# A change to a kernel

A Trainium2 kernel in raw Bass. Each change is traced through the code before it is run; then its result is given, and at the end why.

## The inputs

From the reference program:

~~~python
D_MODEL = 1024
BATCH = 1
SEQ = 256
DEPTH = 2
HEAD_DIM = 64
DIL_PATTERNS = ((128, 1), (512, 4), (2048, 16))
DIL_HEADS = 4
N_DIL_SUB = DIL_HEADS * len(DIL_PATTERNS)
DIL_QKV = N_DIL_SUB * HEAD_DIM
DIL_OUT = DIL_HEADS * HEAD_DIM
DIL_BLOCK = 64
WIN_HALF = 128
WIN_BLOCK = 128
WIN_Q = D_MODEL
WIN_Q_HEADS = WIN_Q // HEAD_DIM
WIN_KV_HEADS = 4
WIN_KV = WIN_KV_HEADS * HEAD_DIM
N_BRANCH = 2
SPLITS = (DIL_QKV, 2 * DIL_QKV, 3 * DIL_QKV,
          3 * DIL_QKV + WIN_Q, 3 * DIL_QKV + WIN_Q + WIN_KV, 3 * DIL_QKV + WIN_Q + 2 * WIN_KV)
IN_COLS = 3 * DIL_QKV + WIN_Q + 2 * WIN_KV + N_BRANCH * D_MODEL
N_EXPERTS = 16
CAPACITY_FACTOR = 2
D_EXPERT = 1024
RMS_EPS = 1e-6
NEG_INF = -1e30
N_MIXERS = 2
EPS = 1e-6
MEM_LEN = 256
MIX_WIDTH = D_MODEL
MEM_HEADS = 4
MEM_HEAD_DIM = 64
MEM_WIDTH = MEM_HEADS * MEM_HEAD_DIM
SEQ_WIDTH = MIX_WIDTH - MEM_WIDTH
A_HEAD_DIM = 64
A_HEADS = SEQ_WIDTH // A_HEAD_DIM
A_KV_RANK = 256
IDX_HEADS = 8
IDX_DIM = 64
Q_BLOCK = 128
def setup_inputs(seed=0):
    out = dict(first_inputs(seed))
    for name, value in second_inputs(seed + 1).items():
        if name != "x":
            out[name + "_2"] = value
    return out
def setup_inputs(seed=0):
    import zlib
    import numpy as np
    out = dict(_drawn_inputs(seed))
    spreads = {}
    factors = {'mem_norm_2': 8.0,
     'ffn_norm_2': 8.0,
     'a_kv_norm_2': 2.77,
     'b_conv_b_2': 9.134,
     'peer_u_2': 2.906,
     'b_d_skip_2': 3.565,
     'b_out_norm_2': 4.943}
    for name, (base, spread) in spreads.items():
        noise = np.random.default_rng([zlib.crc32(name.encode()), seed]).standard_normal(out[name].shape)
        drawn = base * np.exp(spread * noise) if base else spread * noise
        out[name] = __import__('jax').numpy.asarray(drawn.astype(out[name].dtype))
    for name, factor in factors.items():
        out[name] = (out[name] * factor).astype(out[name].dtype)
    return out
~~~

## The kernel

This version passes the check below. Parts that the changes do not touch are left out, as marked.

~~~python
from contextlib import ExitStack
import concourse.bass as bass
from concourse import mybir
F32 = mybir.dt.float32
U32 = mybir.dt.uint32
ALU = mybir.AluOpType
ACT = mybir.ActivationFunctionType
AX_X = mybir.AxisListType.X
P = 128
NEG = -1.0e30
LOW = -3.0e38
PF = {}
PR = {}
CO = {}
def _layout():
    at = 0
# ... lines 17 to 22 left out
    at = 0
    for name, n in (("final", 1024), ("final2", 1024), ("ffn20", 1024), ("ffn21", 1024), ("kvn", 256),
                    ("sink0", 16), ("sink1", 16), ("dtb", 12), ("alog", 12), ("dskip", 12)):
        PR[name] = (at, at + n)
        at += n
# ... lines 28 to 34 stand in the diff
_layout()
class Marks(dict):
# ... lines 37 to 43 left out
    def put(self, name, sem, value):
        assert self.counting != (name in self), name
        assert self.counting or self[name][1] == value, name
        self[name] = (sem, value)
# ... lines 48 to 53 left out
class Lane:
    def __init__(self, e, done, at, in_order):
        self.e, self.done, self.at, self.n, self.in_order, self.met = e, done, at, 0, in_order, {}
    def wait_ge(self, sem, value):
        if value > self.met.get(id(sem), 0):
            self.met[id(sem)] = value
            self.e.wait_ge(sem, value)
    def did(self, inst, *names):
        inst.then_inc(self.done, 1)
        self.n += 1
        for name in names:
            self.at.put(name, self.done, self.n)
        if self.in_order:
            self.wait_ge(self.done, self.n)
    def land(self, inst, sem, count, name=None):
        inst.then_inc(sem, 16)
        count[id(sem)] = count.get(id(sem), 0) + 16
        if name:
            self.at.put(name, sem, count[id(sem)])
# ... lines 73 to 75 left out
    def take(self, name):
        k = self.order.pop(0)
        before, self.held[k] = self.held.get(k), name
        self.order.append(k)
        return k, before
# ... lines 81 to 84 left out
def program(nc, I, out):
    ctx = ExitStack()
    with ctx:
        def sb(name, shape, dt=F32):
# ... lines 89 to 91 left out
        Y = sb("Y", [P, 2, 1024])
        HT = sb("HT", [P, 8, 256])
        wbuf = sb("wbuf", [P, 7, 4096])
        co = sb("co", [P, CO["all"][1]])
        pf = sb("pf", [P, PF["all"][1]])
        X = sb("X", [P, 2, 1024])
# ... lines 98 to 107 left out
        rows_landed = [sem(f"rows_landed{k}") for k in range(8)]
# ... lines 109 to 114 left out
        at = Marks()
        place, shape, in_spare = {}, {}, {}
        def C(name):
            return co[:, CO[name][0]:CO[name][1]]
        ident = C("ident")
# ... lines 120 to 127 left out
        def ps(job):
            return PS[place[job]]
        def two(a, n=None):
            return a.rearrange("p (k t) -> p k t", k=2)
        def arv(a, b, pat=None, **k):
            v = ar[:, a:b]
            return v if pat is None else v.rearrange(pat, **k)
        def drain(steps):
            for _ in steps:
                pass
# ... lines 138 to 143 left out
        def half_of(v, i, h):
            return v[:, i, 512 * h:512 * h + 512]
# ... lines 146 to 308 left out
                               "to": range(4), "nb": 4, "pair": hp, "i": i, "ni": tiles, "pv": pv if last else [],
# ... lines 310 to 341 left out
        QT = arv(0, 4096, "p (c t) -> p c t", c=16)
        KS = [arv(a, a + 256, "p (i n) -> p i n", i=2) for a in (4096, 7936)]
# ... lines 344 to 350 stand in the diff
        EQ = arv(5376, 5888)
        R2 = arv(5888, 6144)
# ... lines 353 to 359 left out
        I12 = arv(6528, 6592, "p (s h n) -> p s h n", s=2, h=2)
# ... lines 361 to 373 left out
        bQM = cbuf[:, 0, 0:256].rearrange("p (c t) -> p c t", c=2)
# ... lines 375 to 380 stand in the diff
        def expert_rows(name, k):
            if name not in in_spare:
                return wtile(name)[:, k, :]
            for piece in spare[in_spare[name]]:
                n = piece.shape[1] // 1024
# ... lines 386 to 391 left out
        def sync_program(S):
            count, tiles = {}, Ring(7)
            def load_parts(name, src, nk, n):
                k, before = tiles.take(name)
                if before:
                    S.wait_ge(*at[f"{before}.used"])
# ... lines 398 to 403 left out
            def table(name, src, n, k, before):
                if before:
                    S.wait_ge(*at[f"{before}.used"])
# ... lines 407 to 509 left out
            for j in range(2):
                load(f"p0.wq{j}", I["peer_w_q_2"][0], 512 * j, 8, 512)
            S.wait_ge(*at["ma.pv5"])
            S.wait_ge(*at["fin.x1"])
            for l in range(2):
                S.land(S.e.dma_start(KS[l], I["sk"][l]), landed[f"keys{l}"], count, f"keys{l}")
            row("row.ffn20", "ffn20")
# ... lines 517 to 523 stand in the diff
            S.wait_ge(*at["p0.y1"])
            row("row.ffn21", "ffn21")
            W = I["b_w_in_2"][0]
            for i in range(2):
                load(f"b{i}.w0", W, 2048, 8, 268)
# ... lines 529 to 537 left out
            S.wait_ge(*at["p1y1"])
# ... lines 539 to 545 left out
        def tensor_program(T):
            banks = Ring(8)
            def take(job, keep=False):
                k, before = banks.take(job)
                if before:
                    T.wait_ge(*at[f"{before}.out"])
                place[job] = k
                if keep:
                    banks.keep(k)
                return PS[k]
            def release(job):
                banks.release(place[job])
            def mm(o, pairs):
                for n, (l, r) in enumerate(pairs):
                    m = T.e.matmul(o, l, r, start=(n == 0), stop=(n == len(pairs) - 1))
                return m
# ... lines 562 to 648 left out
            def raw(p, i, k, before, src=X):
                T.wait_ge(*at[before])
# ... lines 651 to 654 left out
            def two_unscaled(p, jobs, v, rhs, *names):
# ... lines 656 to 664 left out
                T.wait_ge(*at[f"{p}.dg"])
# ... lines 666 to 725 left out
            def mixer(l):
# ... lines 727 to 730 left out
                drain(project(l, jobs[:10]))
# ... lines 732 to 736 left out
                drain(side)
# ... lines 738 to 742 left out
                drain(side)
# ... lines 744 to 773 left out
            def experts(l, extra):
# ... lines 775 to 815 left out
                def places():
                    T.wait_ge(*at[p + "pg"])
# ... lines 818 to 824 left out
                def wide(jobs, name, lhs, halves):
                    for job in jobs:
                        take(job)
                    for c in range(8):
# ... lines 829 to 831 left out
                        for n in range(2):
                            for k in range(4):
                                v = expert_rows(f"{name}.w{c}", k)
                                m = T.e.matmul(ps(jobs[n])[32 * k:32 * k + 32, :], lhs(c, k),
                                               v[:, 512 * n:512 * n + 512], start=(c == 0), stop=(c == 7),
                                               tile_position=(0, 32 * k))
# ... lines 838 to 872 left out
                drain(extra)
            given = {}
            def out_product(half, i, chunks, keep=False):
                job = f"ma.r{half}{i}"
                v = tile(f"ma.wo{half}")
                if job not in given:
                    given[job] = [keep]
                    take(job, keep)
                todo = [c for c in chunks if c not in given[job][1:]]
                for c in todo:
                    T.wait_ge(*at["mm.o.out" if c > 5 else f"ma.os{c // 2}.out"])
                    m = T.e.matmul(ps(job)[:, :], aOT[:, c, 128 * i:128 * i + 128], v[:, c, :],
                                   start=(len(given[job]) == 1), stop=(len(given[job]) == 8))
                    given[job].append(c)
                if todo and len(given[job]) == 9:
                    T.did(m, job, *([f"ma.wo{half}.used"] if i else []))
                    if given[job][0]:
                        release(job)
            def mix_a():
                for i, k in HALVES:
                    raw("ma", i, k, f"fin.y{i}{k}", Y)
                two_unscaled("ma", ("ma.iq0", "ma.iq2"), tile("ma.w2"), HT, "ma.w2.used")
# ... lines 895 to 961 left out
                for n, _ in enumerate(attend("ma", with_bufs(a_units(), tb_a, pb_a), 2)):
# ... lines 963 to 965 left out
                    if n == 7:
# ... lines 967 to 972 stand in the diff
                        T.wait_ge(*at[f"p0.t{i}{k}.out"])
                    chunks_tile(f"p0.w{j}{i}", i, tile(f"p0.wq{j}"), 0, 4)
                out_product(0, 0, (6, 7, 0, 1, 2, 3, 4, 5))
                out_product(1, 0, (6, 7, 0, 1))
                raw("p0", 0, 0, "ma.r00.out")
                out_product(1, 0, (2, 3, 4, 5))
                out_product(0, 1, (6, 7))
                raw("p0", 0, 1, "ma.r10.out")
# ... lines 981 to 991 stand in the diff
                        chunks_tile("p0.w10", 0, tile("p0.wq1"), 0, 4)
                    if n in (4, 6):
                        j = n // 6
                        for k in range(2):
                            T.wait_ge(*at[f"p0.t1{k}.out"])
                        chunks_tile(f"p0.w{j}1", 1, tile(f"p0.wq{j}"), 0, 4, f"p0.wq{j}.used")
# ... lines 998 to 1001 left out
            def route(l, i, q):
                p = f"rt{l}{i}{q}"
                T.wait_ge(*at[f"keys{l}"])
                for name in ([f"p1{i}.q{q}.out"] if l else [f"p0.q{4 * q}.out", f"p0.q{4 * q + 2}.out"] if q > 1 else
                             [f"p0.w{q}{i}.out"]):
                    T.wait_ge(*at[name])
                b = take(p)
# ... lines 1009 to 1016 stand in the diff
                    for k in range(min(4, n - c)):
                        m = tr(b[:, 128 * k:128 * k + 128], src[:, 128 * (c + k):128 * (c + k) + 128])
                    T.did(m, f"{p}.t{c}")
            def chunks_tile(job, i, v, c0, n, *names):
                b = take(job)
                for k in range(n):
                    m = mm(b[:, 128 * k:128 * k + 128],
                           [(v[:, c, c0 + 128 * k:c0 + 128 * k + 128], HT[:, c, 128 * i:128 * i + 128]) for c in range(8)])
                T.did(m, job, *names)
            def mix_b(i):
# ... lines 1027 to 1035 left out
                v = tile(p + "w0")
# ... lines 1037 to 1063 left out
                drain(memory_steps)
# ... lines 1065 to 1119 left out
            def prep_tile(i):
# ... lines 1121 to 1132 left out
                    yield
                yield from route(1, i, 0)
# ... lines 1135 to 1142 stand in the diff
                    nxt = route(l, i, q + 1) if q < 3 else iter(()) if after is None else route(l, after, 0)
                    routed[0] = q == 3 and after is None
                    if (l, i, q) == (0, 0, 0):
                        nxt = second_head(nxt)
# ... lines 1147 to 1162 stand in the diff
                for n in range(2):
                    release(f"acc{l}{i}.{n}")
# ... lines 1165 to 1177 left out
        def vector_program(V):
            def copy(o, i, *names):
                V.did(V.e.tensor_copy(o, i), *names)
            def tt(o, a, b, op, *names):
                V.did(V.e.tensor_tensor(o, a, b, op), *names)
            def ts(o, i, s1, s2, op0, op1, *names):
                if op1 is None:
                    V.did(V.e.tensor_scalar(o, i, s1, None, op0), *names)
                else:
                    V.did(V.e.tensor_scalar(o, i, s1, s2, op0, op1), *names)
            def stt(o, i, s, i1, op0, op1, *names):
                V.did(V.e.scalar_tensor_tensor(out=o, in0=i, scalar=s, in1=i1, op0=op0, op1=op1), *names)
# ... lines 1190 to 1264 left out
            def attend(p, units, lag, nt, after=None):
                for k in range(len(units) + lag + 1):
                    yield
                    if k < len(units):
# ... lines 1269 to 1273 left out
                        for gi, g in enumerate(u["soft"]):
                            for n, (bi, c0, w, tab, col0) in enumerate(g["parts"]):
# ... lines 1276 to 1281 left out
                                dst = u["tb"][:, col0:col0 + w]
                                if len(tab.shape) == 3:
                                    src, dst = two(src), two(dst)
# ... lines 1285 to 1300 left out
                    if 0 <= j < len(units):
                        u, nb = units[j], len(units[j]["blk"])
                        for c in range(0, nb, 4):
                            if (j + c // 4) % 2 == 0:
                                job, m = f"{p}.t{j}.{c}", min(4, nb - c)
                                V.wait_ge(*at[job])
                                if u["before"] >= 0:
                                    V.wait_ge(*at[f"{p}.pv{u['before']}"])
# ... lines 1309 to 1316 left out
            def residual(p, nxt, gname):
                V.wait_ge(*at[nxt + ".wr"])
# ... lines 1319 to 1343 left out
            def mixer(l):
                p = f"m{l}."
                jobs = mixer_jobs()
                drain(projected(l, jobs[:10]))
# ... lines 1348 to 1359 left out
                drain(side)
# ... lines 1361 to 1370 left out
                drain(side)
# ... lines 1372 to 1400 left out
            def experts(l, extra):
# ... lines 1402 to 1481 left out
                drain(extra)
# ... lines 1483 to 1499 left out
            def mix_a():
# ... lines 1501 to 1540 left out
                drain(side)
                V.wait_ge(*at["mm.o"])
# ... lines 1543 to 1548 left out
                drain(attend("ma", with_bufs(a_units(), tb_a, pb_a), 2, 3, heads_m))
            def prep_both():
                def add(half, i):
                    V.wait_ge(*at[f"ma.r{half}{i}"])
                    x = half_of(X, i, half)
                    tt(x, x, ps(f"ma.r{half}{i}")[:, :], ALU.add, f"ma.r{half}{i}.out")
                add(0, 0)
                gained_part("p0", "ffn20", 0, 0)
                add(1, 0)
                mean_a("p0", 0)
                mean_b("p0", 0)
                gained_part("p0", "ffn20", 0, 1)
                scaled("p0", 0)
# ... lines 1562 to 1573 stand in the diff
                tt(Y[:, i, :], Y[:, i, :], gb, ALU.mult, f"p0.y{i}")
            def head_gates(h):
                gi, total = GA[:, 0, 16 * h:16 * h + 16], small(16 + h, 1)
# ... lines 1577 to 1590 stand in the diff
                p = "rt000"
                for c in (2 * h, 2 * h + 1):
# ... lines 1593 to 1595 left out
                tt(CA[:, h].rearrange("p (a b) -> p a b", a=16), TS[:, 2 * h, :].unsqueeze(2).to_broadcast([P, 16, 16]),
                   TS[:, 2 * h + 1, :].unsqueeze(1).to_broadcast([P, 16, 16]), ALU.add)
                top16(BS[:, h, :], PO[:, h, :], CA[:, h, :], R2[:, 0:256])
                ts(GA[:, 0, 16 * h:16 * h + 16], BS[:, h, :], BS[:, h, 0:1], None, ALU.subtract, None, f"rt000.gi{h}")
                yield
                ts(PQ[:, 0, h], PO[:, h], 4, None, ALU.logical_shift_right, None)
                ts(PQ[:, 1, h], PO[:, h], 15, None, ALU.bitwise_and, None)
                copy(PQF[:, :, h], PQ[:, :, h])
                io = C("iota")[:, 0:16].unsqueeze(1).to_broadcast([P, 16, 16])
                e3 = EQ[:, 256 * h:256 * h + 256].rearrange("p (k a) -> p k a", k=16)
                for n in range(2):
# ... lines 1607 to 1614 stand in the diff
                    if n == 6:
                        gate_row(1)
                    if n - 1 in (12, 24):
                        c = LATER[n - 1]
                        evac(f"p0.q{c}", QT[:, c:c + 2, :])
# ... lines 1620 to 1633 left out
            def turn_tile(p, i, gname, n):
                for c in range(0, n, 4):
# ... lines 1636 to 1638 left out
                    tt(HT[:, c:c + m, 128 * i:128 * i + 128],
                       ps(job)[:, 0:128 * m].rearrange("p (k t) -> p k t", k=m),
                       pf[:, g0:g0 + m].unsqueeze(2).to_broadcast([P, m, 128]), ALU.mult, job + ".out")
            def norm_tile(p, i, gname):
# ... lines 1643 to 1646 left out
                yield
                turn_tile(p, i, gname, 8)
# ... lines 1649 to 1657 stand in the diff
                    V.wait_ge(*at[f"{p}x{c // 4 * 4}.out"])
                    w = [pf[:, k0 + 10 * k + c:k0 + 10 * k + c + 1] for k in range(4)]
                    ts(bXC[:, c, :], bXR[:, c, 0:128], w[0], gain("convb", c), ALU.mult, ALU.add)
                    for k in range(1, 4):
                        stt(bXC[:, c, :], bXR[:, c, k:k + 128], w[k], bXC[:, c, :], ALU.mult, ALU.add,
                            *([p + "conv"] if (c, k) == (9, 3) else []))
            def mix_b(i):
# ... lines 1665 to 1701 left out
                drain(memory_steps)
# ... lines 1703 to 1763 left out
            def top16(v, ix, src, scratch):
                V.did(V.e.max(v[:, 0:8], src))
                V.did(V.e.max_index(ix[:, 0:8], v[:, 0:8], src))
                V.did(V.e.match_replace(scratch, v[:, 0:8], src, LOW))
                V.did(V.e.max(v[:, 8:16], scratch))
                V.did(V.e.max_index(ix[:, 8:16], v[:, 8:16], scratch))
            def gates_of(p, gi):
                total = small(16, 2)
# ... lines 1772 to 1778 stand in the diff
                yield
                V.wait_ge(*at[p + ".out"])
                for c in range(4):
                    top16(TS[:, c, :], TIU[:, c, :], SS[:, c, :], R2[:, 0:128])
                    yield
                copy(TIF, TIU, p + ".ss")
                t4 = TS.rearrange("p (h i) n -> p h i n", i=2)
                tt(CA.rearrange("p h (a b) -> p h a b", a=16), t4[:, :, 0, :].unsqueeze(3).to_broadcast([P, 2, 16, 16]),
                   t4[:, :, 1, :].unsqueeze(2).to_broadcast([P, 2, 16, 16]), ALU.add)
                yield
                for h in range(2):
                    top16(BS[:, h, :], PO[:, h, :], CA[:, h, :], R2[:, 0:256])
                    yield
                gi = GA[:, i, 32 * q:32 * q + 32].rearrange("p (h n) -> p h n", h=2)
                tt(gi, BS, BS[:, :, 0:1].to_broadcast([P, 2, 16]), ALU.subtract, p + ".gi")
                ts(PQ[:, 0], PO, 4, None, ALU.logical_shift_right, None)
                ts(PQ[:, 1], PO, 15, None, ALU.bitwise_and, None)
                copy(PQF, PQ)
                yield
                f4 = TIF.rearrange("p (h i) n -> p h i n", i=2)
                io = C("iota")[:, 0:16].unsqueeze(1).unsqueeze(1).to_broadcast([P, 2, 16, 16])
                e4 = EQ.rearrange("p (h k a) -> p h k a", h=2, k=16)
                for n in range(2):
                    tt(e4, PQF[:, n].unsqueeze(3).to_broadcast([P, 2, 16, 16]), io, ALU.is_equal)
                    tt(e4, e4, f4[:, :, n, :].unsqueeze(2).to_broadcast([P, 2, 16, 16]), ALU.mult)
# ... lines 1804 to 1812 stand in the diff
                p = f"p1{i}"
                yield from norm_tile(p, i, "ffn21")
                V.wait_ge(*at["row.ffn21"])
                tt(Y[:, i, :], Y[:, i, :], gb, ALU.mult, f"p1y{i}")
                for _ in range(8):
                    yield
# ... lines 1819 to 1826 stand in the diff
                    if (l, i, q) == (0, 0, 0):
# ... lines 1828 to 1838 stand in the diff
                    drain(nxt)
                drain(side)
            def final_last():
                Yh, m = [half_of(Y, 1, h) for h in range(2)], small(426, 1)
                collect(1, 1)
                V.wait_ge(*at["row.final2"])
                for h in range(2):
                    tt(Yh[h], half_of(X, 1, h), gb[:, 512 * h:512 * h + 512], ALU.mult, f"f1.g{h}")
# ... lines 1847 to 1880 left out
        def scalar_program(A):
            count = {}
            def copy(o, i, *names):
                A.did(A.e.copy(o, i), *names)
            def act(o, i, f, *names, **kw):
                A.did(A.e.activation(o, i, f, **kw), *names)
# ... lines 1887 to 1932 left out
            def attend(p, units, lag, nt, after=None):
                for k in range(len(units) + lag + 1):
                    yield
                    if k < len(units):
# ... lines 1937 to 1940 left out
                        for gi, g in enumerate(u["soft"]):
                            a0, n = g["cols"]
                            bi, c0, _, tab, _ = g["parts"][0]
# ... lines 1944 to 1951 left out
                    if 0 <= j < len(units):
                        u, nb = units[j], len(units[j]["blk"])
                        for c in range(0, nb, 4):
                            if (j + c // 4) % 2:
                                job, m = f"{p}.t{j}.{c}", min(4, nb - c)
                                A.wait_ge(*at[job])
                                if u["before"] >= 0:
                                    A.wait_ge(*at[f"{p}.pv{u['before']}"])
# ... lines 1960 to 1967 left out
            def mixer(l):
# ... lines 1969 to 1975 left out
                drain(projected(l, jobs[:10]))
# ... lines 1977 to 1982 left out
                drain(side)
# ... lines 1984 to 1990 left out
                drain(attend(f"m{l}.win", with_bufs(win_units(l), tb_win, pb_win), 2, 3, heads_b))
# ... lines 1992 to 2018 left out
            def experts(l, extra):
# ... lines 2020 to 2053 left out
                drain(extra)
# ... lines 2055 to 2107 left out
            def prep_both():
                for half in range(2):
                    A.wait_ge(*at[f"ma.r{half}0.out"])
                    square("p0", 0, half)
                scaled("p0", 0)
                queries(0, 0)
# ... lines 2114 to 2126 stand in the diff
                act(gi, gi, ACT.Exp, f"rt000.ge{h}")
            def second_head(nxt):
# ... lines 2129 to 2134 stand in the diff
                    yield
                yield from nxt
            def queries(j, i):
                A.wait_ge(*at[f"p0.w{j}{i}"])
                copy(QT[:, 4 * j:4 * j + 4, 128 * i:128 * i + 128],
                     ps(f"p0.w{j}{i}")[:, :].rearrange("p (k t) -> p k t", k=4), f"p0.w{j}{i}.out")
            def later_queries():
                for n in range(26):
# ... lines 2143 to 2146 left out
                    if n - 1 in (8, 18):
                        c = LATER[n - 1]
                        evac(f"p0.q{c}", QT[:, c:c + 2, :])
                    yield
            def square_row(p, src, junk):
                act(junk, src, ACT.Square, f"{p}.sq", accum_out=small(424, 1))
            def root_row(p):
# ... lines 2154 to 2159 stand in the diff
                root_row(p)
                yield
                A.wait_ge(*at[f"{p}.r"])
                act(Y[:, i, :], X[:, i, :], ACT.Copy, f"{p}.y", scale=small(425, 1))
                yield
            def mix_b(i):
# ... lines 2166 to 2197 left out
                drain(memory_steps)
# ... lines 2199 to 2206 left out
                for c, m in ((0, 4), (4, 2)):
                    A.wait_ge(*at[f"{p}xs{c}"])
# ... lines 2209 to 2237 left out
            def route(l, i, q):
                p = f"rt{l}{i}{q}"
                yield
                A.wait_ge(*at[p])
                before = {(0, 0, 0): None, (0, 1, 0): "rt003", (1, 0, 0): "rt013", (1, 1, 0): "rt103"}.get(
                    (l, i, q), f"rt{l}{i}{q - 1}")
                if before:
                    A.wait_ge(*at[before + ".ss"])
                scores = ps(p)[:, :].rearrange("p (k n) -> p k n", k=4)
                if l:
                    copy(SS, scores, p + ".out")
                else:
                    A.wait_ge(*at[f"p0.r{i}"])
                    act(SS, scores, ACT.Copy, p + ".out", scale=rstd2[:, i:i + 1])
                for _ in range(8):
                    yield
                gi = GA[:, i, 32 * q:32 * q + 32].rearrange("p (h n) -> p h n", h=2)
                A.wait_ge(*at[p + ".gi"])
                act(gi, gi, ACT.Exp, p + ".ge")
                for _ in range(4):
                    yield
            routed = [True]
            def prep_tile(i):
# ... lines 2261 to 2270 left out
                    yield
                yield from route(1, i, 0)
# ... lines 2273 to 2278 stand in the diff
                    if (l, i, q) == (0, 0, 0):
# ... lines 2280 to 2306 stand in the diff
                A.wait_ge(*at["f1.g1"])
# ... lines 2308 to 2313 stand in the diff
                root_row(f"f{i}")
# ... lines 2315 to 2329 left out
        def pool_program(G):
            count, rows = {}, Ring(8)
# ... lines 2332 to 2334 left out
                G.did(G.e.tensor_tensor(dst, src, C("nhalf")[:, 0:src.shape[1]], ALU.pow), root)
# ... lines 2336 to 2338 left out
            def gather(l, i):
                for j in range(128):
                    if (l, i) == (0, 0) and j in (0, 16):
                        G.wait_ge(*at[f"rt000.ix{j // 16}"])
                    elif j % 32 == 0:
                        G.wait_ge(*at[f"rt{l}{i}{j // 32}.ix"])
                    name = f"g{l}{i}.{j}"
                    k, before = rows.take(name)
                    G.wait_ge(*at[f"{before}.used"])
                    place[name] = k
                    G.land(G.e.indirect_dma_start(
                        out=rows_of(name), out_offset=None, in_=I["puv"],
                        in_offset=bass.IndirectOffsetOnAxis(ap=IX[:, i, j:j + 1], axis=0)), rows_landed[k], count, name)
                    if (l, i, j) == (0, 0, 0):
                        power("p0.ms1", "p0.r1", rstd2[:, 1:2], rstd2[:, 1:2])
            G.wait_ge(*at["consts"])
            for l in range(2):
                powers(f"m{l}")
# ... lines 2357 to 2383 left out
        at.counting = False
        block = ctx.enter_context(nc.Block())
        @block.sync
        def _(e):
            sync_program(Lane(e, None, at, False))
        @block.gpsimd
        def _(e):
            pool_program(Lane(e, pool_done, at, True))
        @block.scalar
        def _(e):
            scalar_program(Lane(e, scalar_done, at, True))
        @block.vector
        def _(e):
            vector_program(Lane(e, vector_done, at, True))
        @block.tensor
        def _(e):
            tensor_program(Lane(e, tensor_done, at, False))
def _constants():
# ... lines 2402 to 2408 left out
    sd, sw = slopes(12), slopes(16)
# ... lines 2410 to 2430 left out
    def put(name, a):
        co[:, CO[name][0]:CO[name][1]] = a
    q = np.arange(128)[None, :]
    put("ident", p == q)
    put("uinc", p <= q)
    put("ustr", p < q)
    put("ones", 1.0)
    k = np.arange(256)[None, :]
    put("causal", np.concatenate([np.where(k <= p + 128 * i, 0.0, NEG) for i in range(2)], axis=1))
# ... lines 2440 to 2445 stand in the diff
    g = {k: np.asarray(v) for k, v in inputs.items()}
    a = {k: np.ascontiguousarray(g[k]) for k in (
# ... lines 2448 to 2456 left out
        return np.concatenate(parts, axis=1)
# ... lines 2458 to 2508 left out
~~~

## The check

Each version is built for the chip and then run in the instruction-level simulator with its race detector on. The run must end, and the outputs must be finite and agree with the reference within bounds. A version can fail by a data race, a semaphore race, a deadlock, NaN or inf, wrong values, a read of memory that it has not written, or a refusal by the build. The simulator fills memory that was never written with NaN and refuses most reads of bytes that still belong to an earlier tile.

## Change 1, to the kernel above

~~~diff
--- before.py
+++ after.py
@@ -28,7 +28,7 @@
     PR["all"] = (0, at)
     at = 0
     for name, n in (("ident", 128), ("uinc", 128), ("ustr", 128), ("ones", 128), ("causal", 512), ("mt", 128),
-                    ("iota", 32), ("nhalf", 2)):
+                    ("iota", 32), ("nhalf", 2), ("quad", 32)):
         CO[name] = (at, at + n)
         at += n
     CO["all"] = (0, at)
@@ -344,7 +344,8 @@
         GA = arv(6656, 6912, "p (i n) -> p i n", i=2)
         IX = arU[:, 6912:7168].rearrange("p (i n) -> p i n", i=2)
         DT = arv(7168, 7424, "p (i n) -> p i n", i=2)
-        DG = arv(7424, 7936, "p (k n) -> p k n", k=4)
+        DG = arv(7424, 7552, "p (k n) -> p k n", k=4)
+        GP = arv(7552, 7808, "p (i n) -> p i n", i=2)
         JK = arv(14336, 15360)
         SS = arv(4352, 4864, "p (c n) -> p c n", c=4)
         CA = arv(4864, 5376, "p (h n) -> p h n", h=2)
@@ -375,6 +376,19 @@
         b_dt, b_da, b_nac, b_u1, b_u2, b_ng = (small(256 + 12 * k, 12) for k in range(6))
         b_eb = small(412, 12)
         LATER = {8: 8, 12: 10, 18: 12, 24: 14}
+        GATHERS = [(q, g, b) for q in range(4) for g in range(4) for b in range(8)]
+        FIRST = [(0, g, b) for h in range(2) for g in range(4) for b in range(4 * h, 4 * h + 4)]
+        def gather_of(l, i, j):
+            q, g, b = FIRST[j] if (l, i) == (0, 0) and j < 32 else GATHERS[j]
+            return g, 32 * q + 8 * g + b
+        def copies_of(g):
+            return wbuf[:, shape["copies"], 1024 * g:1024 * g + 1024]
+        COMING = {(0, 0): (0, 1), (0, 1): (1, 0), (1, 0): (1, 1)}
+        READY = {(0, 0): "p0.y0", (0, 1): "p0.y1", (1, 0): "p1y0", (1, 1): "p1y1"}
+        def last_of(g):
+            return 103 + 8 * g
+        def four(v):
+            return v.rearrange("p (b s) -> p b s", s=4)
         def rows_of(name):
             k = place[name]
             return wbuf[:, shape["row_tiles"][k // 2], 2048 * (k % 2):2048 * (k % 2) + 2048]
@@ -517,7 +531,8 @@
             before_rows = ("ma.uk", "ma.uv", "ma.wo0", "ma.wo1")
             shape["row_tiles"] = [shape[name][0] for name in before_rows]
             shape["rows"] = [before_rows[k // 2] for k in range(8)]
-            for k in shape["row_tiles"]:
+            shape["copies"] = shape["ma.w0"][0]
+            for k in (*shape["row_tiles"], shape["copies"]):
                 tiles.keep(k)
             for j in range(2, 4):
                 load(f"p0.wq{j}", I["peer_w_q_2"][0], 512 * j, 8, 512)
@@ -967,6 +982,30 @@
                         T.wait_ge(*at["ma.kt4.out"])
                     if n in ahead:
                         out_product(*ahead[n], True)
+            def copies(l, i, g):
+                T.wait_ge(*at[READY[l, i]])
+                for h in range(2):
+                    job = f"yr{l}{i}.{g}{h}"
+                    b = take(job)
+                    T.did(mm(b[:, :], [(ident[:, 32 * g:32 * g + 32].unsqueeze(1).to_broadcast([P, 4, 32]),
+                                        Y[:, i, 512 * h:512 * h + 512])]), job)
+            def spread(job, *srcs):
+                b, c = take(job), 0
+                for src in srcs:
+                    v = four(src)
+                    n = v.shape[1]
+                    for g in range(4):
+                        for k in range(4):
+                            m = T.e.matmul(b[32 * k:32 * k + 32, c + n * g:c + n * g + n], ident[:, 32 * g:32 * g + 32],
+                                           v[:, :, k], start=True, stop=True, tile_position=(0, 32 * k))
+                    c += 4 * n
+                T.did(m, job)
+            def spread_index(h):
+                T.wait_ge(*at[f"rt000.if{h}"])
+                spread(f"rt000.pi{h}", I12[:, 0, h])
+            def spread_gates(h):
+                T.wait_ge(*at[f"rt000.gt{h}"])
+                spread(f"rt000.pg{h}", GA[:, 0, 16 * h:16 * h + 16])
             def prep_both():
                 def queries(j, i):
                     for k in range(2):
@@ -981,11 +1020,15 @@
                 out_product(0, 1, (0,))
                 queries(0, 0)
                 out_product(0, 1, (1, 2))
-                drain(route(0, 0, 0))
+                next(route(0, 0, 0))
+                for g in range(4):
+                    copies(0, 0, g)
                 out_product(0, 1, (3, 4, 5))
+                spread_index(0)
                 out_product(1, 1, (6, 7, 0, 1, 2, 3, 4, 5))
                 for k in range(2):
                     raw("p0", 1, k, f"ma.r{k}1.out")
+                spread_gates(0)
             def later_queries():
                 for n in range(26):
                     if n == 1:
@@ -1009,8 +1052,11 @@
                 for k in range(4):
                     m = mm(b[:, 128 * k:128 * k + 128], [(QT[:, 4 * q + k, 128 * i:128 * i + 128], KS[l][:, k % 2, :])])
                 T.did(m, p)
-                for _ in range(13):
-                    yield
+                for _ in range(14):
+                    yield
+                T.wait_ge(*at[p + ".gt"])
+                spread(p + ".pm", I12[:, 0].rearrange("p h n -> p (h n)"), GA[:, i, 32 * q:32 * q + 32])
+                yield
             def turn_tile(p, src, n):
                 for c in range(0, n, 4):
                     b = take(f"{p}.t{c}")
@@ -1135,8 +1181,17 @@
             def second_head(nxt):
                 for _ in range(4):
                     yield
+                spread_index(1)
+                yield
+                for n in range(4):
+                    if n == 1:
+                        spread_gates(1)
+                    next(nxt)
+                    next(nxt)
+                    yield
                 yield from nxt
             def stage(l, i, after, side, rate):
+                begun, coming = set(), COMING.get((l, i))
                 acc = [take(f"acc{l}{i}.{n}", keep=True) for n in range(2)]
                 routed[0] = False
                 for q in range(4):
@@ -1147,16 +1202,23 @@
                     for j in range(32 * q, 32 * q + 32):
                         if j % 2 == 0:
                             next(nxt, None)
-                            if j % 4 and not rate:
+                            if j % 32 in (0, 16, 20):
                                 next(nxt, None)
                             for _ in range(rate):
                                 next(side, None)
+                        if j == 2 and (l, i) != (0, 0):
+                            copies(l, i, 3)
+                        if coming and j in (106, 114, 122):
+                            copies(*coming, (j - 106) // 8)
                         name = f"g{l}{i}.{j}"
                         T.wait_ge(*at[name])
                         T.wait_ge(*at[f"dg{l}{i}.{j}"])
+                        g, _ = gather_of(l, i, j)
                         for n in range(2):
-                            m = T.e.matmul(acc[n][:, :], DG[:, j % 4, :], rows_of(name)[:, 1024 + 512 * n:1536 + 512 * n],
-                                           start=(j == 0), stop=(j == 127))
+                            o = 32 * ((g + 2 * n) % 4)
+                            m = T.e.matmul(acc[n][o:o + 32, :], DG[:, j % 4, :], rows_of(name)[:, 1024 + 512 * n:1536 + 512 * n],
+                                           start=(g not in begun), stop=(j == last_of(g)), tile_position=(0, o))
+                        begun.add(g)
                         T.did(m, f"dm{l}{i}.{j}", name + ".used")
                     drain(nxt)
                 drain(side)
@@ -1562,12 +1624,14 @@
                 gate_row(0)
                 V.wait_ge(*at["rt000.out"])
                 drain(route_head(0))
+                head_spread("i", 0)
                 add(0, 1)
                 add(1, 1)
                 mean_a("p0", 1)
                 mean_b("p0", 1)
                 scaled("p0", 1)
                 head_gates(0)
+                head_spread("g", 0)
             def gate_row(i):
                 V.wait_ge(*at["row.ffn20"])
                 V.wait_ge(*at[f"p0.b{i}"])
@@ -1577,14 +1641,27 @@
                 V.wait_ge(*at[f"rt000.ge{h}"])
                 red(total, gi, ALU.add)
                 recip(total, total)
-                ts(gi, gi, total, None, ALU.mult, None, f"rt000.ga{h}")
+                ts(gi, gi, total, None, ALU.mult, None, f"rt000.gt{h}")
+            def head_spread(kind, h):
+                job = f"rt000.p{kind}{h}"
+                V.wait_ge(*at[job])
+                src = ps(job)[:, 0:16].rearrange("p (g b) -> p g b", g=4)
+                dst = (IX if kind == "i" else GP)[:, 0, 0:32].rearrange("p (g b) -> p g b", g=4)[:, :, 4 * h:4 * h + 4]
+                if kind == "i":
+                    ts(dst, src, 0.0, None, ALU.add, None, f"rt000.ix{h}", job + ".out")
+                else:
+                    copy(dst, src, f"rt000.ga{h}", job + ".out")
             def second_head(nxt):
                 yield from route_head(1)
+                head_spread("i", 1)
+                yield
                 for n in range(4):
                     next(nxt)
                     next(nxt)
+                    if n == 0:
+                        head_gates(1)
                     if n == 2:
-                        head_gates(1)
+                        head_spread("g", 1)
                     yield
                 yield from nxt
             def route_head(h):
@@ -1607,8 +1684,7 @@
                     tt(e3, PQF[:, n, h].unsqueeze(2).to_broadcast([P, 16, 16]), io, ALU.is_equal)
                     tt(e3, e3, TIF[:, 2 * h + n].unsqueeze(1).to_broadcast([P, 16, 16]), ALU.mult)
                     red(I12[:, n, h], e3, ALU.add)
-                stt(I12[:, 0, h], I12[:, 0, h], 128.0, I12[:, 1, h], ALU.mult, ALU.add)
-                ts(IX[:, 0, 16 * h:16 * h + 16], I12[:, 0, h], 0.0, None, ALU.add, None, f"{p}.ix{h}")
+                stt(I12[:, 0, h], I12[:, 0, h], 128.0, I12[:, 1, h], ALU.mult, ALU.add, f"{p}.if{h}")
                 yield
             def later_queries():
                 for n in range(26):
@@ -1649,9 +1725,11 @@
                 yield
             def collect(l, i):
                 V.wait_ge(*at[f"dm{l}{i}.127"])
-                for n in range(2):
-                    xs = half_of(X, i, n)
-                    tt(xs, xs, ps(f"acc{l}{i}.{n}")[:, :], ALU.add, f"acc{l}{i}.{n}.out")
+                xs = half_of(X, i, 0)
+                tt(xs, xs, ps(f"acc{l}{i}.0")[:, :], ALU.add, f"acc{l}{i}.0.out")
+                V.wait_ge(*at[f"acc{l}{i}.sw"])
+                xs = half_of(X, i, 1)
+                tt(xs, xs, half_of(Y, i, 0), ALU.add, f"acc{l}{i}.1.out")
             def convolve(i, cs):
                 p, k0 = f"b{i}.", PF["conv"][0]
                 for c in cs:
@@ -1772,7 +1850,7 @@
                 V.wait_ge(*at[p + ".ge"])
                 red(total, gi, ALU.add)
                 recip(total, total)
-                tt(gi, gi, total.unsqueeze(2).to_broadcast([P, 2, 16]), ALU.mult, p + ".ga")
+                tt(gi, gi, total.unsqueeze(2).to_broadcast([P, 2, 16]), ALU.mult, p + ".gt")
             def route(l, i, q):
                 p = f"rt{l}{i}{q}"
                 yield
@@ -1804,9 +1882,12 @@
                     red(I12[:, n], e4, ALU.add)
                     yield
                 stt(I12[:, 0], I12[:, 0], 128.0, I12[:, 1], ALU.mult, ALU.add)
-                ts(IX[:, i, 32 * q:32 * q + 32].rearrange("p (h n) -> p h n", h=2), I12[:, 0], float(l * 16384), None,
-                   ALU.add, None, p + ".ix")
                 gates_of(p, gi)
+                yield
+                yield
+                V.wait_ge(*at[p + ".pm"])
+                ts(IX[:, i, 32 * q:32 * q + 32], ps(p + ".pm")[:, 0:32], float(l * 16384), None, ALU.add, None, p + ".ix")
+                copy(GP[:, i, 32 * q:32 * q + 32], ps(p + ".pm")[:, 32:64], p + ".ga", p + ".pm.out")
                 yield
             routed = [True]
             def prep_tile(i):
@@ -1819,8 +1900,13 @@
                 while not routed[0]:
                     yield
                 yield from route(1, i, 0)
+            def copied(l, i, g):
+                job = f"yr{l}{i}.{g}0"
+                V.wait_ge(*at[job])
+                copy(copies_of(g)[:, 0:512], ps(job)[:, :], job + ".out")
             def stage(l, i, after, side, rate):
                 routed[0] = False
+                coming = COMING.get((l, i))
                 for q in range(4):
                     nxt = route(l, i, q + 1) if q < 3 else iter(()) if after is None else route(l, after, 0)
                     routed[0] = q == 3 and after is None
@@ -1828,11 +1914,18 @@
                         nxt = second_head(nxt)
                     for j in range(32 * q, 32 * q + 32):
                         V.wait_ge(*at[f"g{l}{i}.{j}"])
-                        V.did(V.e.tensor_tensor_reduce(JK, rows_of(f"g{l}{i}.{j}")[:, 0:1024], Y[:, i, :], 1.0, 0.0,
-                                                       ALU.mult, ALU.add, DT[:, i, j:j + 1]), f"dot{l}{i}.{j}")
+                        g, c = gather_of(l, i, j)
+                        for h in range(2):
+                            V.wait_ge(*at[f"yr{l}{i}.{g}{h}.out"])
+                        V.did(V.e.tensor_tensor_reduce(JK, rows_of(f"g{l}{i}.{j}")[:, 0:1024], copies_of(g), 1.0, 0.0,
+                                                       ALU.mult, ALU.add, DT[:, i, c:c + 1]), f"dot{l}{i}.{j}")
+                        if j == 3 and (l, i) != (0, 0):
+                            copied(l, i, 3)
+                        if coming and j in (107, 115, 123):
+                            copied(*coming, (j - 107) // 8)
                         if j % 2:
                             next(nxt, None)
-                            if j % 4 == 3 and not rate:
+                            if j % 32 in (1, 17, 21):
                                 next(nxt, None)
                             for _ in range(rate):
                                 next(side, None)
@@ -2114,13 +2207,31 @@
                 steps = route(0, 0, 0)
                 next(steps)
                 next(steps)
+                for g in range(2):
+                    for h in range(2):
+                        copied(0, 0, g, h)
                 head_exp(0)
+                for g in range(2, 4):
+                    for h in range(2):
+                        copied(0, 0, g, h)
                 for half in range(2):
                     A.wait_ge(*at[f"ma.r{half}1.out"])
                     square("p0", 1, half)
                 scaled("p0", 1)
                 for k in range(2):
                     gained_part("p0", "ffn20", 1, k)
+            def copied(l, i, g, h):
+                job = f"yr{l}{i}.{g}{h}"
+                A.wait_ge(*at[job])
+                before = {(0, 1): "00", (1, 0): "01", (1, 1): "10"}.get((l, i))
+                if before:
+                    A.wait_ge(*at[f"dot{before}.{last_of(g)}"])
+                copy(copies_of(g)[:, 512 * h:512 * h + 512], ps(job)[:, :], job + ".out")
+            def swapped(l, i):
+                A.wait_ge(*at[f"dm{l}{i}.127"])
+                for k in range(2):
+                    copy(Y[64 * k:64 * k + 64, i, 0:512], ps(f"acc{l}{i}.1")[64 - 64 * k:128 - 64 * k, :],
+                         *([f"acc{l}{i}.sw"] if k else []))
             def head_exp(h):
                 gi = GA[:, 0, 16 * h:16 * h + 16]
                 A.wait_ge(*at[f"rt000.gi{h}"])
@@ -2129,6 +2240,7 @@
                 for _ in range(4):
                     yield
                 head_exp(1)
+                yield
                 for _ in range(4):
                     next(nxt)
                     next(nxt)
@@ -2154,6 +2266,8 @@
                 A.wait_ge(*at[f"{p}.ms"])
                 act(small(425, 1), small(424, 1), ACT.Sqrt, f"{p}.sr")
             def norm_tile(p, i, before):
+                if p == f"b{i}n":
+                    swapped(0, i)
                 A.wait_ge(*at[before])
                 square_row(p, X[:, i, :], Y[:, i, :])
                 yield
@@ -2273,6 +2387,7 @@
             def stage(l, i, after, side, rate):
                 before = {(0, 1): "00", (1, 0): "01", (1, 1): "10"}
                 routed[0] = False
+                coming = COMING.get((l, i))
                 for q in range(4):
                     nxt = route(l, i, q + 1) if q < 3 else iter(()) if after is None else route(l, after, 0)
                     routed[0] = q == 3 and after is None
@@ -2280,27 +2395,33 @@
                         nxt = second_head(nxt)
                     for j in range(32 * q, 32 * q + 32):
                         A.wait_ge(*at[f"dot{l}{i}.{j}"])
-                        d = DT[:, i, j:j + 1]
+                        _, c = gather_of(l, i, j)
+                        d = DT[:, i, c:c + 1]
                         act(d, d, ACT.Gelu)
                         if (l, i) == (0, 0) and j in (0, 16):
                             A.wait_ge(*at[f"rt000.ga{j // 16}"])
                         elif j % 32 == 0:
                             A.wait_ge(*at[f"rt{l}{i}{q}.ga"])
-                        act(d, d, ACT.Copy, scale=GA[:, i, j:j + 1])
+                        act(d, d, ACT.Copy, scale=GP[:, i, c:c + 1])
                         if j > 3:
                             A.wait_ge(*at[f"dm{l}{i}.{j - 4}"])
                         elif (l, i) in before:
                             A.wait_ge(*at[f"dm{before[l, i]}.{124 + j}"])
-                        act(DG[:, j % 4, :], ident, ACT.Copy, f"dg{l}{i}.{j}", scale=d)
+                        act(DG[:, j % 4, :], C("quad"), ACT.Copy, f"dg{l}{i}.{j}", scale=d)
+                        if j == 3 and (l, i) != (0, 0):
+                            copied(l, i, 3, 1)
+                        if coming and j in (107, 115, 123):
+                            copied(*coming, (j - 107) // 8, 1)
                         if j % 2:
                             next(nxt, None)
-                            if j % 4 == 3 and not rate:
+                            if j % 32 in (1, 17, 21):
                                 next(nxt, None)
                             for _ in range(rate):
                                 next(side, None)
                     drain(nxt)
                 drain(side)
             def final_last():
+                swapped(1, 1)
                 for h in range(2):
                     A.wait_ge(*at[f"acc11.{h}.out"])
                     act(JK[:, 0:512], half_of(X, 1, h), ACT.Square, f"f1.sq{h}", accum_out=small(424 + h, 1))
@@ -2308,6 +2429,7 @@
                 A.wait_ge(*at["f1.r"])
                 act(half_of(Y, 1, 1), half_of(Y, 1, 1), ACT.Copy, "f1.y1", scale=small(427, 1))
             def final_tile(i):
+                swapped(1, i)
                 A.wait_ge(*at[f"acc1{i}.1.out"])
                 square_row(f"f{i}", X[:, i, :], Y[:, i, :])
                 yield
@@ -2440,6 +2562,7 @@
     put("mt", np.where(p <= q, 0.0, NEG))
     put("iota", np.arange(32)[None, :])
     put("nhalf", -0.5)
+    put("quad", p % 32 == np.arange(32)[None, :])
     return {"cd": cd, "cw": cw.reshape(4, 128, 1536), "oh": oh, "co": co}
 def _arrays(inputs):
     import numpy as np
~~~

### Trace

**Step 1, the hunks.**
- Constants: `("quad", 32)` is added to `CO` and filled by `put("quad", p % 32 == ...)`.
- Arena: DG shrinks to 7424:7552 (4 × 32). GP takes 7552:7808. IX stays at 6912:7168.
- Helpers: `GATHERS`, `FIRST`, `gather_of`, `copies_of`, `COMING`, `READY`, `last_of`, `four`.
- Sync: one more wbuf tile, that of `ma.w0`, is kept.
- Tensor: `copies`, `spread`, `spread_index` and `spread_gates` are new, the route takes a `.pm` bank, and the acc matmuls become 32-column tiles.
- Vector: `head_spread`, the `.if`, `.gt` and `.pm` marks, `copied`, dots against `copies_of(g)` into `DT[..c]`, and `collect` reading half of Y.
- Scalar: `copied`, `swapped`, and GP and DT at column c.
- Constants function: quad is put.
- Pool: no hunk. The offset is +121 at old line 2308 and +122 at old line 2440, and the one line between comes from `swapped(1, i)`, so `gather` stands as printed.

**Step 2, arena sizes.** DG `(k n)` with k=4 gives n=32, 128 words, ending at 7552. GP has 256 words and ends at 7808, inside the old DG end of 7936. KS[1] starts at 7936. Nothing overlaps.

**Step 3, does `spread` put slots where the dots expect them?** For src [128, 32], `four` gives [P, 8, 4] and n=8. Output partition 32k+s, column 8g+b, receives src[32g+s, 4b+k]. Gather (q, g, b) thus names column 32q+8g+b, with partition 32k+s serving token 32g+s. `copies` uses identity columns 32g..32g+31 four times over, so partition 32k+s holds Y of token 32g+s. These agree. In the `.pm` bank the second source starts at c=32 and V reads 32:64. The indices are small integers times 1.0, so their values survive.

**Step 4, head halves.** With n=4, `spread_index(h)` fills 16 columns, 4g+b. `head_spread` writes `[:, :, 4*h:4*h+4]` of a (g=4, b=8) view. For h=0 these are columns 0-3, 8-11, 16-19 and 24-27. For h=1 they are 4-7, 12-15, 20-23 and 28-31. FIRST[0..3] is (0,0,0..3), columns 0-3. FIRST[4] is (0,1,0), column 8. FIRST[12] is (0,3,0), column 24. FIRST[16] is (0,0,4), column 4. V and A both take c from `gather_of`.

**Step 5, accumulators.** `o = 32 * ((g + 2 * n) % 4)`: acc0 holds group g at 32g, and acc1 holds groups 0,1,2,3 at 64,96,0,32. `start=(g not in begun)` occurs once per bank and quadrant, because `begun.add(g)` follows both n. The Trainium skill's PSUM page gives a zero region of one bank times the quadrants written, so one group's start does not clear another's. The last gather of g is 96+8g+7 = `last_of(g)`. DG is quad times d per partition, giving the sum over the four k. `swapped` moves acc1[64:128] to Y[0:64] and acc1[0:64] to Y[64:128], restoring token order.

**Step 6, can the swap overwrite a live Y?** A waits `dm{l}{i}.127`. The last `copies(l,i,3)` is issued at j=2 of the same stage (for (0,0) in `prep_both`), earlier in T, and the skill's TensorE page has matmuls completing in program order. V reads after `.sw`, and `acc.1.out` follows V's read, so the bank is not reused under A.

**Step 7, the copies buffer.** At j=107, group 0's last dot, 103, has passed on V, whose lane waits for itself. A waits `dot{before}.{last_of(g)}`. At 115 and 123 the last dots are 111 and 119. Group 3 is copied at j=3 of the next stage and first used at 24. For (0,0) A copies all eight halves in `prep_both`, under the names V waits on. V also waits both `.out` marks before each dot. No open edge appears here.

**Step 8, I12, GA and GP reuse.** T waits `.gt`, and V waits `.pm` before the next I12 write. GP[:, 0] for layer 1 is written after `collect(0,0)`, whose wait on dm00.127 covers A's scale reads. The ordering of side work before `p1y0`, and whether two free wbuf tiles suffice for mix_b, depend on omitted lines and are not guessed.

**Step 9, who supplies Pool's index columns?** Pool runs:
`if (l, i) == (0, 0) and j in (0, 16): G.wait_ge(*at[f"rt000.ix{j // 16}"])`
and then reads `ap=IX[:, i, j:j+1]`. For j ≥ 32, and in every other stage, `gather_of` returns 32q+8g+b = j, so column j is right. For (0,0) with j < 32 it is not.
- j=0: Pool waits ix0 and reads column 0. c is 0. Right.
- j=3: column 3. Right.
- j=4: Pool reads column 4, while V and A use c=8. Column 4 is written only by `head_spread("i", 1)`.
- j=12: Pool reads column 12, also a head-1 column.

**Step 10, could head 1 already be written when gather 4 issues?** V's `second_head` runs inside `stage(0,0)`, whose first statement per j is a wait on `g00.j`. T reaches `spread_index(1)` only on the fifth step of its iterator: j=0 gives two steps, j=2 and j=4 one each, and j=6 the fifth. T therefore passes `g00.4` and `g00.5` first. So gather 4 must land before the spread that produces column 4 even issues. The order is fixed: gather 4 always reads column 4 before this stage's index is there.

**Step 11, what column 4 then holds.** The removed line `ts(IX[:, 0, 16*h:16*h+16], ...)` was the one that filled 0..15 before ix0. Now columns 4-7 hold whatever the shared arena last had at word 6916, or NaN fill if nothing. Earlier contents there are in omitted lines. Float bit patterns, NaN included, read as unsigned give indices near 10^9, far past the expert rows, and the printed call gives no bounds argument. An all-zero remnant would instead fetch row 0 and give wrong sums.

**Step 12, a race as well?** V writes columns 12-15 in the same `head_spread`. Gather 12 needs only the row slot freed by dm00.4, so it may read while V writes, and nothing orders the pair. This comes later than gather 4.

**Step 13, weighing.** Layout, swap and accumulation hold. Pool's column order does not follow `FIRST`, and the mismatch is certain on every schedule. The earliest consequence is gather 4 indexing with stale or unwritten arena words, so an access outside the table is the likeliest stop. The race on columns 12-15 ranks second, and wrong values third, should the stale words be harmless.

Verdict before the run: it reads memory that it has not written, or goes out of bounds (chance of passing: 3 in 100).

### Result

The version was refused by the build.

~~~text
AssertionError: matmul: the stationary operand (lhsT) lowers to [[1218, 128], [0, 4], [1, 32]], which must be a [K, M] pattern with exactly one free dimension (got 3 dims including the partition dim); slice or rearrange lhsT so its free dims merge (the compiler back end: "RHS AP can only have one free dimension")
  line 1235, in tensor_program: prep_both()
  line 1025, in prep_both: copies(0, 0, g)
  line 990, in copies: T.did(mm(b[:, :], [(ident[:, 32 * g:32 * g + 32].unsqueeze(1).to_broadcast([P, 4, 32]),
  line 575, in mm: m = T.e.matmul(o, l, r, start=(n == 0), stop=(n == len(pairs) - 1))
~~~

## Trying a fix

The message refuses the stationary operand of `copies`: `ident[:, 32 * g:32 * g + 32]`, repeated by `to_broadcast([P, 4, 32])`, becomes [[1218, 128], [0, 4], [1, 32]]. Steps 0 and 1 cannot merge, so two free dimensions remain where one is allowed. Change 1 added that line. Four 32-column tiles, as in `spread`, give the same copies without constants of 512 more words. Behind it, steps 9 and 10 already found that Pool reads column j instead of `FIRST`'s column; `gather_of` must supply it. Between `out_product(0, 1, (6, 7))` and its last chunks stand eight new takes besides `rt000`, the queries and that of `raw`, on eight banks. Unless a left-out line keeps `ma.r01`'s bank, a take waits for `ma.r01.out` before that product is finished, likely a deadlock; keeping it prevents that.

~~~diff
--- before.py
+++ after.py
@@ -988,6 +988,8 @@
                     job = f"yr{l}{i}.{g}{h}"
                     b = take(job)
-                    T.did(mm(b[:, :], [(ident[:, 32 * g:32 * g + 32].unsqueeze(1).to_broadcast([P, 4, 32]),
-                                        Y[:, i, 512 * h:512 * h + 512])]), job)
+                    for k in range(4):
+                        m = T.e.matmul(b[32 * k:32 * k + 32, :], ident[:, 32 * g:32 * g + 32],
+                                       Y[:, i, 512 * h:512 * h + 512], start=True, stop=True, tile_position=(0, 32 * k))
+                    T.did(m, job)
             def spread(job, *srcs):
                 b, c = take(job), 0
@@ -1016,5 +1018,5 @@
                 raw("p0", 0, 0, "ma.r00.out")
                 out_product(1, 0, (2, 3, 4, 5))
-                out_product(0, 1, (6, 7))
+                out_product(0, 1, (6, 7), True)
                 raw("p0", 0, 1, "ma.r10.out")
                 out_product(0, 1, (0,))
@@ -2466,4 +2468,5 @@
                         G.wait_ge(*at[f"rt{l}{i}{j // 32}.ix"])
                     name = f"g{l}{i}.{j}"
+                    _, c = gather_of(l, i, j)
                     k, before = rows.take(name)
                     G.wait_ge(*at[f"{before}.used"])
@@ -2471,5 +2474,5 @@
                     G.land(G.e.indirect_dma_start(
                         out=rows_of(name), out_offset=None, in_=I["puv"],
-                        in_offset=bass.IndirectOffsetOnAxis(ap=IX[:, i, j:j + 1], axis=0)), rows_landed[k], count, name)
+                        in_offset=bass.IndirectOffsetOnAxis(ap=IX[:, i, c:c + 1], axis=0)), rows_landed[k], count, name)
                     if (l, i, j) == (0, 0, 0):
                         power("p0.ms1", "p0.r1", rstd2[:, 1:2], rstd2[:, 1:2])
~~~

Each stationary operand is now a plain [128, 32] slice, and the four outputs fill separate quadrants of the bank, so the copies hold token 32g+s on partition 32k+s. Pool, Vector and Scalar then agree on the column, and gathers 0 to 15 use only head 0's columns. The kept bank leaves one fewer to rotate during the copies, which Scalar frees in order. What remains open is in left-out lines: whether the tile of `ma.w0` is still free, and the timing of `p1y0`. Chance of passing: 55 in 100.

The patched version passed the check.

The patched version passed the check; it was not run on a chip. This cures the refused operand and keeps the fourfold copy; `copies` gives up one matmul per half for four. The run does not show that the column edit or the kept bank was needed, since neither was tested alone. The bank edit guesses at left-out lines: whether `ahead` already opens `ma.r01` with its bank kept is not printed. The doubts about `ma.w0` and `p1y0` did not show in this run.

## Why change 1 failed

The deciding rule comes from the message: a stationary operand must have exactly one free dimension. Merging the two in `copies` would need an outer step of 32, the inner count, but a broadcast gives 0. Before the change, the stationary operands in the printed lines, such as `DG[:, j % 4, :]` and `v[:, c, c0 + 128 * k:c0 + 128 * k + 128]`, were plain slices with one free dimension.

On a chip. The build refuses this version, so no program exists and nothing reaches a chip.

The trace in hindsight. Step 3 went wrong. It said "`copies` uses identity columns 32g..32g+31 four times over" and checked only the resulting layout, without asking whether a zero-step broadcast may stand in the `l` position of `mm`. `spread`, in the same hunk, uses plain 32-column slices. Step 13 inherited the error: its "Layout, swap and accumulation hold" passed `copies`, and it named an access outside the table as the likeliest stop, where the build refused the version first.

Steps 9 and 10 found a real mismatch in Pool's column. The build stopped before any gather, so no run met it; the patched version mends it. What stale words would do was not run.

No step followed the banks through `prep_both`. `out_product(0, 1, (6, 7))` asks for no kept bank, and `copies` takes eight banks from `Ring(8)` before chunks 3, 4 and 5. Unless a left-out line keeps it, a take that reaches that bank waits for `ma.r01.out` before T has finished `ma.r01`: likely a deadlock, which no run showed. The patched version keeps the bank.

To carry over. When a change gives a matmul a new stationary operand, broadcast, strided or rearranged, write out the stationary operand's [step, count] pairs and check that the free dims merge into one, as this build demands, before tracing what values it yields.
